# A change to a kernel

A Trainium2 kernel in Tile. Each change is traced through the code before it is run; then its result is given, and at the end why.

## The inputs

From the reference program:

~~~python
D_MODEL = 1024
BATCH = 1
SEQ = 512
DEPTH = 1
CHUNK = 64
POOL_WIDTH = D_MODEL // 2
POOL_GROUPS = 4
POOL_GROUP_DIM = POOL_WIDTH // POOL_GROUPS
POOL_WINDOWS = (2, 4, 8, 16)
CONV_WIDTH = D_MODEL // 2
CONV_K = 31
D_FF = 4 * D_MODEL
IN_COLS = POOL_WIDTH + 2 * CONV_WIDTH + 2 * D_MODEL
EPS = 1e-6
DEPTH_2 = 2
N_A_LAYERS = DEPTH_2 // 2
N_B_LAYERS = DEPTH_2 - N_A_LAYERS
A_HEADS = 8
A_DK = 128
A_DV = 128
A_CONV = 4
A_CHUNK = 64
A_QK = A_HEADS * A_DK
A_V = A_HEADS * A_DV
A_IN = 2 * A_QK + 2 * A_V + 2 * A_HEADS
B_HEADS = 16
B_KV_HEADS = 4
B_GROUP = B_HEADS // B_KV_HEADS
B_DH = 64
B_WINDOW = 128
B_BLOCK = 128
FFN_DIM = 2816
FFN_CONV = 3
_drawn_inputs = setup_inputs
def setup_inputs(seed=0):
    out = dict(first_inputs(seed))
    for name, value in second_inputs(seed + 1).items():
        if name != "x":
            out[name + "_2"] = value
    return out
def setup_inputs(seed=0):
    import zlib
    import numpy as np
    out = dict(_drawn_inputs(seed))
    spreads = {}
    factors = {'conv_ln_b': 5.376,
     'a_onorm_2': 3.128,
     'kv_norm_2': 4.917,
     'kv_b_2': 5.575,
     'b_norm_2': 8.0,
     'b_b_q_2': 8.0,
     'b_b_o_2': 14.699,
     'f_conv_b_2': 4.492,
     'b_sinks_2': 8.0}
    for name, (base, spread) in spreads.items():
        noise = np.random.default_rng([zlib.crc32(name.encode()), seed]).standard_normal(out[name].shape)
        drawn = base * np.exp(spread * noise) if base else spread * noise
        out[name] = __import__('jax').numpy.asarray(drawn.astype(out[name].dtype))
    for name, factor in factors.items():
        out[name] = (out[name] * factor).astype(out[name].dtype)
    return out
~~~

## The kernel

This version passes the check below. Parts that the changes do not touch are left out, as marked.

~~~python
from contextlib import ExitStack
from itertools import chain, islice
import numpy as np
import concourse.bass as bass
import concourse.tile as tile
from concourse import mybir
from concourse._compat import with_exitstack
F32 = mybir.dt.float32
F32R = mybir.dt.float32r
I32 = mybir.dt.int32
AF = mybir.ActivationFunctionType
ALU = mybir.AluOpType
PSUM = bass.MemoryType.PSUM
P = 128
S = 512
D = 1024
NT = D // P
NB = S // P
Q = 32
ROWS = Q + 8
EPS = 1e-6
CONV_K = 31
WINDOWS = (2, 4, 8, 16)
FH = 2816
NH = FH // P
HEADS = 8
NEG = -1.0e30
def _stream(w, order=None):
    k, m = w.shape[0] // P, w.shape[1] // P
    t = w.reshape(k, P, m, P).transpose(2, 0, 1, 3)
    if order is not None:
        t = t[np.asarray(order)]
    t = t.reshape(k * m // 8, 8, P, P).transpose(0, 2, 1, 3)
    return np.ascontiguousarray(t.reshape(k * m // 8, P, 8 * P))
def _col(v):
    return v.reshape(-1, P).T
def _taps(w):
    k, c = w.shape
    return w.reshape(k, c // P, P).transpose(2, 1, 0).reshape(P, -1)
EARLY = 12
W_IN_ORDER = [c for j in range(4) for c in (4 + j, 8 + j)] + [
    c for j in range(8) for c in (12 + j, 20 + j)]
W_IN_ORDER[8 + EARLY:8 + EARLY] = range(4)
A_IN_ORDER = [c for h in range(8) for c in (8 + h, h, 16 + h)] + list(range(24, 32))
F_UP_ORDER = [c for j in range(NH) for c in (j, NH + j)]
O_PHASES = 16, 32
O_ORDER = [(m, k) for m in range(NT) for k in range(4)] + [(m, k) for k in range(4, NT) for m in range(3)] + [
    (m, k) for m in range(3, NT) for k in range(4, NT)]
HALVES = slice(0, S // 2), slice(S // 2, S)
SPLIT = 24
AHEAD = 7
VECS = {}
NA, NBB = 14, 7
XLEAD = 1
SD = 6, 11, 14
GROUP = 4
STAGES = ("mixer1", "mlp1", "delta", "ffn0", "attn", "ffn1", "final")
def _pack(i):
    f = {k: np.asarray(v) for k, v in i.items()}
    vecs = {
        "pool_scale": _col(f["pool_scale"][0]),
        "conv_w": _taps(f["conv_w"][0]),
        "conv_b": _col(f["conv_b"][0]),
        "ln_g": _col(f["conv_ln_g"][0]),
        "ln_b": _col(f["conv_ln_b"][0]),
        "g_mix_post": _col(f["norm_mix_post"][0]),
        "g_mlp_pre": _col(f["norm_mlp_pre"][0]),
        "g_mlp_post": _col(f["norm_mlp_post"][0]),
        "a_norm": _col(f["a_norm_2"][0]),
        "a_conv": _taps(f["a_conv_w_2"][0]),
        "a_onorm": _col(f["a_onorm_2"][0]),
        "kv_norm": _col(f["kv_norm_2"]),
        "kv_bk": _col(f["kv_b_2"][:256]),
        "b_norm": _col(f["b_norm_2"][0]),
        "bq": _col(_qperm(f["b_b_q_2"][0])),
        "bo": _col(f["b_b_o_2"][0]),
        "f_norm0": _col(f["f_norm_2"][0]),
        "f_norm1": _col(f["f_norm_2"][1]),
        "f_conv0": _taps(f["f_conv_w_2"][0]),
        "f_conv1": _taps(f["f_conv_w_2"][1]),
        "f_b0": _col(f["f_conv_b_2"][0]),
        "f_b1": _col(f["f_conv_b_2"][1]),
        "final": _col(f["final_norm_2"]),
    }
    o = 0
    for k, v in vecs.items():
        VECS[k] = (o, v.shape[1])
        o += v.shape[1]
    a = {"vecs": np.ascontiguousarray(np.concatenate(list(vecs.values()), axis=1))}
    a["first"] = np.ascontiguousarray(_col(f["norm_mix_pre"][0]))
    a["xT"] = np.ascontiguousarray(f["x"][0].T.reshape(NT, P, S))
    a["w_in"] = _stream(f["w_in"][0], W_IN_ORDER)
    a["pool_w"] = np.ascontiguousarray(f["pool_w"][0].transpose(1, 0, 2).reshape(P, 4 * P))
    a["w_pool_out"] = _stream(f["w_pool_out"][0])
    a["w_conv_out"] = _stream(f["w_conv_out"][0])
    a["w_o"] = _stream(f["w_o"][0])
    a["w_up"] = _stream(f["w_up"][0])
    wd = f["w_down"][0]
    a["w_down0"] = _stream(wd[:2048])
    a["w_down1"] = _stream(wd[2048:])
    cnt = np.zeros((P, 64), np.float32)
    for g, w in enumerate(WINDOWS):
        cnt[:, g * 16:g * 16 + w] = 1.0 / np.arange(1, w + 1, dtype=np.float32)
    a["cnt"] = cnt
    a["ident"] = np.eye(P, dtype=np.float32)
    w = f["a_w_in_2"][0]
    a["a_w_in"] = _stream(w[:, :4096], A_IN_ORDER)
    ba = np.zeros((D, P), np.float32)
    ba[:, :16] = w[:, 4096:]
    a["a_w_ba"] = _stream(ba)
    a["a_rows"] = np.ascontiguousarray(np.broadcast_to(
        np.concatenate([f["a_A_log_2"][0], f["a_dt_bias_2"][0]])[None], (P, 16)))
    wo = f["a_w_out_2"][0]
    a["a_w_out0"] = _stream(wo[:D // 2])
    a["a_w_out1"] = _stream(wo[D // 2:])
    for n in range(2):
        a[f"f_up{n}"] = _stream(f["f_w_up_2"][n], F_UP_ORDER)
        a[f"f_down{n}"] = _stream(f["f_w_down_2"][n])
    a["kw"] = _stream(f["kv_w_2"][:, :256])
    a["vw"] = np.ascontiguousarray(f["kv_w_2"][:, 256:].reshape(2, 4, P, 256).transpose(0, 2, 1, 3).reshape(2, P, 1024))
    a["vb"] = np.ascontiguousarray(np.broadcast_to(f["kv_b_2"][None, 256:], (P, 256)))
    a["wq"] = _stream(_qperm(f["b_w_q_2"][0]))
    a["wo"] = _stream(np.concatenate([_qperm(f["b_w_o_2"][0].T).T[k * P:k * P + P, m * P:m * P + P]
                                      for m, k in O_ORDER], axis=1))
    so = _qperm(np.repeat(f["b_sinks_2"][0], 64))[::64]
    a["sinks"] = np.ascontiguousarray(np.broadcast_to(so[None], (P, 16)))
    dist = np.arange(P)[:, None] + P - np.arange(2 * P)[None, :]
    a["dist"] = np.where((dist >= 0) & (dist < P), -dist, NEG).astype(np.float32)
    i = np.arange(P)
    a["tri"] = (i[:, None] <= i[None, :]).astype(np.float32)
    a["negtri"] = np.where(i[:, None] <= i[None, :], 0.0, NEG).astype(np.float32)
    return a
def _qperm(w):
    idx = []
    for base in (0, 8):
        for j in range(4):
            for h in (base + j, base + 4 + j):
                idx.extend(range(h * 64, h * 64 + 64))
    return w[..., np.asarray(idx)]
class OutProj:
    LEAD = 3
    def __init__(self, net, src, xs, done):
        self.net, self.xs, self.done, self.k = net, xs, done, 0
        self.kt = len(xs)
        self.st = net.stream(src, self.kt)
        self.ps = None
    def grow(self, aux=0):
        self.ps = [self.net.acc() for _ in range(self.LEAD)] + [self.net.aux() for _ in range(aux)]
    def head(self, upto):
        if self.ps is None:
            self.grow()
        while self.k < upto:
            for m, ps in enumerate(self.ps):
                self.net.mm3(ps, self.st(m, self.k), self.xs[self.k], self.k == 0, self.k == self.kt - 1)
                yield
            self.k += 1
    def rest(self):
        for _ in self.head(self.kt):
            pass
        for m, ps in enumerate(self.ps):
            self.done(m, ps)
        for m in range(len(self.ps), NT):
            self.done(m, self.net.lin(self.st, m, self.xs))
class Net:
    def __init__(self, ctx, tc, a, out, stages):
        self.tc, self.nc, self.a, self.out, self.stages = tc, tc.nc, a, out, stages
        e = ctx.enter_context
        self.cp = e(tc.tile_pool(name="cp", bufs=1))
        self.wp = e(tc.tile_pool(name="wp", bufs=3))
        self.xp = e(tc.tile_pool(name="xp", bufs=NT))
        self.hp = e(tc.tile_pool(name="hp", bufs=52))
        self.ctx = ctx
        self.tp = e(tc.tile_pool(name="tp", bufs=6))
        self.sp = e(tc.tile_pool(name="sp", bufs=12))
        self.dp = e(tc.tile_pool(name="dp", bufs=4, space=bass.MemoryType.DRAM))
# ... lines 176 to 180 left out
    def name(self, s):
        self.n += 1
        return f"{s}{self.n}"
    def const(self, src, dt=F32):
        t = self.cp.tile(list(src.shape), dt, name=self.name("c"))
        self.nc.sync.dma_start(out=t, in_=src)
        return t
    def hconst(self, src):
        t = self.hid()[:, :src.shape[1]]
        self.nc.sync.dma_start(out=t, in_=src)
        return t
    def hid(self, dt=F32):
        return self.hp.tile([P, S], dt, tag="hid", name=self.name("h"))
    def tmp(self, dt=F32):
        return self.tp.tile([P, S], dt, tag="tmp", name=self.name("t"))
    def small(self, w=NB):
        return self.sp.tile([P, w], F32, tag="sm", name=self.name("s"))
    def acc(self):
        return self.ps.tile([P, S], F32, tag="mm", name=self.name("m"))
    def aux(self):
        return self.pa.tile([P, S], F32, tag="aux", name=self.name("a"))
    def vec(self, name, j=0):
        if name is None:
            return self.first[:, j:j + 1]
        o, _ = VECS[name]
        return self.vecs[:, o + j:o + j + 1]
    def weights(self, src, cols=8 * P):
        nc = self.nc
        raw = self.wp.tile([P, 8 * P], F32, tag="wr", name=self.name("wr"), bufs=3)[:, :cols]
        wh = self.wp.tile([P, 8 * P], F32R, tag="wh", name=self.name("wh"))[:, :cols]
        wl = self.wp.tile([P, 8 * P], F32R, tag="wl", name=self.name("wl"))[:, :cols]
        p = self.tc.cur_priority
        self.marks.append(p)
        with self.tc.high_priority(offset=p - self.marks[max(0, len(self.marks) - self.lead)]):
            nc.sync.dma_start(out=raw, in_=src)
            nc.scalar.copy(out=wh, in_=raw)
            nc.vector.tensor_tensor(out=wl, in0=raw, in1=wh.bitcast(F32), op=ALU.subtract)
        return wh, wl
    def later(self, step):
        p = self.tc.cur_priority
        self.slot = max(self.slot, p) + step
        return self.tc.high_priority(offset=p - self.slot)
    def stream(self, src, kt, units=()):
        units = dict(enumerate(units))
        def block(m, k):
            b = m * kt + k
            u, o = divmod(b, 8)
            if u not in units:
                units[u] = self.weights(src[u])
            wh, wl = units[u]
            return wh[:, o * P:(o + 1) * P], wl[:, o * P:(o + 1) * P]
        return block
    def mm3(self, ps, w, x, start, stop):
        nc = self.nc
        nc.tensor.matmul(ps, lhsT=w[0], rhs=x[0], start=start, stop=False)
        nc.tensor.matmul(ps, lhsT=w[0], rhs=x[1], start=False, stop=False)
        nc.tensor.matmul(ps, lhsT=w[1], rhs=x[0], start=False, stop=stop)
    def lin_steps(self, st, m, xs, done):
        ps = self.acc()
        n = len(xs)
        for k in range(n):
            self.mm3(ps, st(m, k), xs[k], k == 0, k == n - 1)
            if k == n - 1:
                done(ps)
            yield
    def lin(self, st, m, xs):
        got = []
        for _ in self.lin_steps(st, m, xs, got.append):
            pass
        return got[0]
    @staticmethod
    def weave(*jobs):
        jobs = [[g, n, 0] for g, n in jobs]
        while jobs:
            j = min(jobs, key=lambda t: (t[2] + 0.5) / t[1])
            j[2] += 1
            if next(j[0], jobs) is jobs:
                jobs.remove(j)
    def split(self, src, hi, lo, scale=None):
        nc = self.nc
        if scale is None:
            nc.scalar.copy(out=hi, in_=src)
            nc.vector.tensor_tensor(out=lo, in0=src, in1=hi.bitcast(F32), op=ALU.subtract)
        else:
            nc.scalar.activation(out=hi, in_=src, func=AF.Copy, scale=scale)
            nc.vector.scalar_tensor_tensor(out=lo, in0=src, scalar=scale, in1=hi.bitcast(F32),
                                           op0=ALU.mult, op1=ALU.subtract)
        return hi, lo
    def xsplit(self, k, src, scale):
        hi = self.xp.tile([P, S], F32R, tag="xh", name=self.name("xh"))
        lo = self.xp.tile([P, S], F32R, tag="xl", name=self.name("xl"))
        return self.split(src, hi, lo, scale)
    def hsplit(self, src, scale=None):
        return self.split(src, self.hid(F32R), self.hid(F32R), scale)
    def rsqrt(self, v, e=None):
        nc = self.nc
        y, t = self.small(v.shape[1]), self.small(v.shape[1])
        nc.vector.tensor_scalar(out=y.bitcast(I32), in0=v.bitcast(I32), scalar1=-0.5,
                                scalar2=float(0x5F3759DF), op0=ALU.mult, op1=ALU.add)
        for _ in range(3):
            if e is None:
# ... lines 282 to 290 left out
    def colsum(self, x):
        ps = self.aux()
        for b in range(NB):
            self.nc.tensor.matmul(ps[:, b:b + 1], lhsT=x[:, b * P:(b + 1) * P], rhs=self.ones[:, 0:1],
                                  start=True, stop=True)
        return ps[:, :NB]
    def bcast(self, y, copy=True):
        nc = self.nc
        dg = self.tmp()
        for b in range(NB):
            nc.vector.tensor_scalar(out=dg[:, b * P:(b + 1) * P], in0=self.ident, scalar1=y[:, b:b + 1],
                                    scalar2=None, op0=ALU.mult)
        ps = self.aux()
        nc.tensor.matmul(ps, lhsT=self.ones, rhs=dg, start=True, stop=True)
        if not copy:
            return ps
        R = self.tp.tile([P, S], F32, tag="R", name=self.name("R"), bufs=2)
        nc.scalar.copy(out=R, in_=ps)
        return R
    def sumsq(self, acc, src):
        nc = self.nc
        if acc is None:
            acc = self.tp.tile([P, S], F32, tag="sq", name=self.name("sq"), bufs=2)
            nc.scalar.activation(out=acc, in_=src, func=AF.Square)
            return acc
        t = self.tmp()
        nc.scalar.activation(out=t, in_=src, func=AF.Square)
        nc.vector.tensor_tensor(out=acc, in0=acc, in1=t, op=ALU.add)
        return acc
    def rms(self, acc, n, copy=True):
        v = self.small()
        self.nc.vector.tensor_scalar(out=v, in0=self.colsum(acc), scalar1=1.0 / n, scalar2=EPS,
                                     op0=ALU.mult, op1=ALU.add)
        y = self.rsqrt(v)
        return y, self.bcast(y, copy)
    def setup(self):
        nc, a = self.nc, self.a
        self.vecs = self.cp.tile(list(a["vecs"].shape), F32, name="vecs")
        self.x = [self.hid() for _ in range(NT)]
        self.first = self.cp.tile([P, NT], F32, name="first")
        nc.sync.dma_start(out=self.first, in_=a["first"])
        self.ahead = self.weights(a["w_in"][0])
        for k in range(NT):
            nc.sync.dma_start(out=self.x[k], in_=a["xT"][k])
            if k == XLEAD:
                self.marks = [self.tc.cur_priority] * self.lead
        nc.sync.dma_start(out=self.vecs, in_=a["vecs"])
        self.ident = self.const(a["ident"])
        self.cnt = self.const(a["cnt"])
        self.ones = self.cp.tile([P, P], F32, name="ones")
        nc.gpsimd.memset(self.ones, 1.0)
    def prenorm(self, gain):
        sq, xs = None, []
        for k in range(NT):
            xs.append(self.xsplit(k, self.x[k], self.vec(gain, k)))
        for k in range(NT):
            sq = self.sumsq(sq, self.x[k])
        return xs, self.rms(sq, D)
    def lin_split(self, st, kt, xs, done):
        blocks = [(m, k) for m in range(NT) for k in range(kt)]
        mixed = blocks[-SPLIT][0] if blocks[-SPLIT][1] else None
        ps = {}
        def step(m, k, c):
            key = m, c.start if m == mixed else 0
            if key not in ps:
                ps[key] = self.acc()
            x = xs[k]
            self.mm3(ps[key][:, c], st(m, k), (x[0][:, c], x[1][:, c]), k == 0, k == kt - 1)
            if k == kt - 1:
                done(m, ps[key], c)
        for m, k in blocks[:-SPLIT]:
            for c in HALVES if m == mixed else (slice(0, S),):
                step(m, k, c)
        for c in HALVES:
# ... lines 365 to 367 left out
    def fold(self, sq, src, c, first):
        nc = self.nc
        if first:
            nc.scalar.activation(out=sq[:, c], in_=src, func=AF.Square)
            return
        t = self.tmp()
        nc.scalar.activation(out=t[:, c], in_=src, func=AF.Square)
        nc.vector.tensor_tensor(out=sq[:, c], in0=sq[:, c], in1=t[:, c], op=ALU.add)
    def half_rms(self, sq, i):
        nc = self.nc
        ps, h = self.aux(), S // 2
        for j in range(2):
            nc.tensor.matmul(ps[:, j:j + 1], lhsT=self.blk(sq, 2 * i + j), rhs=self.ones[:, 0:1],
                             start=True, stop=True)
        v = self.small(2)
        nc.vector.tensor_scalar(out=v, in0=ps[:, 0:2], scalar1=1.0 / D, scalar2=EPS, op0=ALU.mult, op1=ALU.add)
        y = self.rsqrt(v)
        dg = self.tmp()
        for j in range(2):
            nc.vector.tensor_scalar(out=self.blk(dg, j), in0=self.ident, scalar1=y[:, j:j + 1], scalar2=None,
                                    op0=ALU.mult)
        nc.tensor.matmul(ps[:, h:], lhsT=self.ones, rhs=dg[:, :h], start=True, stop=True)
        return ps[:, h:]
    def begin(self, gain, heads=()):
# ... lines 392 to 397 left out
        R = []
        next(steps)
        for i in range(2):
            next(steps, None)
            R.append(self.half_rms(sq, i))
        xs = [(self.xp.tile([P, S], F32R, tag="xh", name=self.name("xh")),
               self.xp.tile([P, S], F32R, tag="xl", name=self.name("xl"))) for _ in range(NT)] if gain else []
        pss = [self.acc() for _ in heads]
        for i, c in enumerate(HALVES):
            for k in range(NT):
# ... lines 408 to 410 left out
                if gain:
                    hi, lo = self.split(x, xs[k][0][:, c], xs[k][1][:, c], self.vec(gain, k))
                    for (st, m), ps in zip(heads, pss):
                        self.mm3(ps[:, c], st(m, k), (hi, lo), k == 0, k == NT - 1)
        if not gain:
            return
# ... lines 417 to 420 left out
    def mixer1(self):
        nc, a = self.nc, self.a
        xs, (_, R) = self.prenorm(None)
# ... lines 424 to 442 left out
        def gate(j):
            pg = self.lin(st, 8 + j + (4 if j >= EARLY else 0), xs)
            t = self.hid()
            nc.vector.tensor_tensor(out=t, in0=pg, in1=R, op=ALU.mult)
            nc.scalar.activation(out=t, in_=t, func=AF.Sigmoid)
            gates.append(t)
# ... lines 449 to 473 left out
        M = self.aux()
# ... lines 475 to 499 left out
        sq = self.tp.tile([P, S], F32, tag="sq", name=self.name("sq"), bufs=2)
        ys = [self.hid() for _ in range(NT)]
        def done(m, ps, c):
            self.fold(sq, ps[:, c], c, m == 0)
            nc.scalar.activation(out=ys[m][:, c], in_=ps[:, c], func=AF.Copy, scale=self.vec("g_mix_post", m))
        self.carry = self.lin_split(st, NT, merged, done), sq, ys
    def mlp1(self):
        nc, a = self.nc, self.a
        st = self.stream(a["w_up"], NT)
        xs, (_, R), pss = self.begin("g_mlp_pre", [(st, m) for m in range(3)])
# ... lines 510 to 524 left out
        sq = self.tp.tile([P, S], F32, tag="sq", name=self.name("sq"), bufs=2)
        def done(m, ps, c):
            t = part[m][:, c]
            nc.vector.tensor_tensor(out=t, in0=ps[:, c], in1=t, op=ALU.add)
            self.fold(sq, t, c, m == 0)
            nc.scalar.activation(out=t, in_=t, func=AF.Copy, scale=self.vec("g_mlp_post", m))
# ... lines 531 to 533 left out
    def sized(self, w, tag, bufs, dt=F32):
        return self.sp.tile([P, w], dt, tag=tag, name=self.name(tag), bufs=bufs)
    def conv4(self, ps, R, c, u=None):
# ... lines 537 to 547 left out
        return out
    def blk(self, t, b):
        return t[:, b * P:(b + 1) * P]
    def transpose4(self, src):
        ps = self.aux()
        for b in range(NB):
            self.nc.tensor.transpose(self.blk(ps, b), self.blk(src, b), self.ident)
        return ps
    def c4(self, t):
        return t[:, :P].rearrange("p (b c) -> p b c", c=Q)
    def quads(self):
        for q in range(0, P, Q):
            yield slice(q, q + Q)
    def mm4(self, lhs, rhs, k=slice(0, P), m=slice(0, P), n=slice(0, P)):
        ps = self.aux()
        o = slice(0, m.stop - m.start)
        for b in range(NB):
            self.nc.tensor.matmul(self.blk(ps, b)[o, n], lhsT=self.blk(lhs, b)[k, m], rhs=self.blk(rhs, b)[k, n],
                                  start=True, stop=True)
        return ps
    def rep(self, t, p=slice(0, P)):
        return t[p].unsqueeze(1).to_broadcast([p.stop - p.start, NB, t.shape[1]])
    def v4(self, t):
        return t[:, :S].rearrange("p (b c) -> p b c", c=P)
    def spill(self, t):
        d = self.dp.tile([P, S], F32, tag="spill", name=self.name("spill"), bufs=8)
        self.nc.sync.dma_start(out=d, in_=t)
        return d
    def unspill(self, d):
        t = self.hid()
        self.nc.sync.dma_start(out=t, in_=d)
        return t
    def delta_scalars(self, ps, y):
        nc, a = self.nc, self.a
        V, A = nc.vector, nc.scalar
        col = lambda n: self.cp.tile([P, NB, n], F32, name=self.name("d"))
# ... lines 584 to 590 left out
        V.tensor_scalar(out=t, in0=ba[:, :, 0:8], scalar1=-1.0, scalar2=80.0, op0=ALU.mult, op1=ALU.min)
        A.activation(out=t, in_=t, func=AF.Exp)
        V.tensor_scalar(out=t, in0=t, scalar1=1.0, scalar2=None, op0=ALU.add)
        V.reciprocal(out=beta, in_=t)
        rows = self.const(a["a_rows"])
        na = self.cp.tile([P, 8], F32, name="na")
        A.activation(out=na, in_=rows[:, 0:8], func=AF.Exp)
        yield
        z, e, u, c, sp = col(8), col(8), col(8), col(8), col(8)
        V.tensor_tensor(out=z, in0=ba[:, :, 8:16], in1=self.rep(rows[:, 8:16]), op=ALU.add)
        A.activation(out=e, in_=z, func=AF.Abs)
        A.activation(out=e, in_=e, func=AF.Exp, scale=-1.0)
        V.tensor_scalar(out=u, in0=e, scalar1=1.0, scalar2=None, op0=ALU.add)
        V.scalar_tensor_tensor(out=c, in0=u, scalar=-1.0, in1=e, op0=ALU.add, op1=ALU.subtract)
        V.reciprocal(out=sp, in_=u)
        V.tensor_tensor(out=c, in0=c, in1=sp, op=ALU.mult)
        A.activation(out=u, in_=u, func=AF.Ln)
        V.scalar_tensor_tensor(out=sp, in0=z, scalar=0.0, in1=u, op0=ALU.max, op1=ALU.add)
        V.tensor_tensor(out=sp, in0=sp, in1=c, op=ALU.subtract)
        g = col(8)
        V.scalar_tensor_tensor(out=g, in0=sp, scalar=-1.0, in1=self.rep(na), op0=ALU.mult, op1=ALU.mult)
        yield
        ps = self.aux()
# ... lines 614 to 621 left out
        A.activation(out=egl, in_=gl, func=AF.Exp)
        A.activation(out=egc, in_=gc, func=AF.Exp)
        V.tensor_tensor(out=ekl, in0=gl, in1=gc, op=ALU.subtract)
        A.activation(out=ekl, in_=ekl, func=AF.Exp)
        V.tensor_scalar(out=neg, in0=egc, scalar1=-1.0, scalar2=None, op0=ALU.mult)
# ... lines 627 to 632 left out
        A.copy(out=rows[0:ROWS], in_=pr[0:ROWS])
        lo = slice(Q, ROWS)
        V.tensor_tensor(out=rows[lo], in0=pr[lo], in1=rows[lo].bitcast(F32), op=ALU.subtract)
        ngc = col(8)
        V.tensor_scalar(out=ngc, in0=gc, scalar1=-1.0, scalar2=None, op0=ALU.mult)
        self.d = dict(ngc=ngc, beta=beta, egc=egc, ekl=ekl, egl=egl, neg=neg, rows=rows)
    def decay(self, h):
        pg = self.aux()
        self.nc.tensor.matmul(pg, lhsT=self.blk(self.sel[h // 4], h % 4), rhs=self.d["rows"], start=True, stop=False)
        self.nc.tensor.matmul(pg, lhsT=self.identr, rhs=self.negtri, start=False, stop=True)
        E = self.hid()
        for b in range(NB):
            self.nc.scalar.activation(out=self.blk(E, b), in_=self.blk(pg, b), func=AF.Exp,
                                      bias=self.d["ngc"][:, b, h:h + 1])
        return E
    def delta_fill(self, st, xs, R, start):
        for u in range(start, 3 * HEADS):
            yield from self.lin_steps(st, u, xs, lambda ps, u=u: self.projected(u, ps, R))
        yield from self.delta_gate(st, range(HEADS), xs, R)
    def projected(self, u, ps, R, scaled=None):
        h, i = divmod(u, 3)
        self.heads[h]["kqv"[i]] = self.conv4(ps, R, (8, 0, 16)[i] + h, scaled)
    def delta_a(self, h):
        nc, d, s = self.nc, self.d, self.heads[h]
        V, A = nc.vector, nc.scalar
        yield
        ss, junk = self.small(8), self.tmp()
        pk, kT = self.transpose4(s["k"]), self.hid()
        for b in range(NB):
            A.activation(out=self.blk(junk, b), in_=self.blk(pk, b), func=AF.Square, accum_out=ss[:, b:b + 1])
        A.copy(out=kT, in_=pk)
# ... lines 664 to 668 left out
        V.tensor_scalar(out=v, in0=ss, scalar1=EPS, scalar2=None, op0=ALU.add)
# ... lines 670 to 672 left out
        A.copy(out=vT, in_=self.transpose4(s["v"]))
# ... lines 674 to 685 left out
        E = self.decay(h)
        self.heads[h] = dict(E=E, k=s["k"], kd=kT, vb=vT, q=s["q"], x=x, z=z, rk=rk, rq=r[:, 4:8])
        yield
    def delta_b(self, h):
        nc, s = self.nc, self.heads[h]
        V = nc.vector
        LT, E = self.hid(), s["E"]
# ... lines 693 to 710 left out
    def delta_solve(self, g):
        nc = self.nc
        V = nc.vector
        src, dst = self.scr[g]
        n, m, h = GROUP * 4 * NB, Q // 2, S // Q
        L, W = [self.hid(), self.hid()], self.hid()
# ... lines 717 to 740 left out
        for i in range(2):
            k = slice(i * m // 2, (i + 1) * m // 2)
            nc.scalar.copy(out=L3[i][rows(0), 1], in_=W3[rows(1), k])
            V.tensor_copy(out=L3[i][rows(0), 0], in_=W3[rows(0), k])
            nc.sync.dma_start(out=dst.rearrange("h b d (u j) i -> u (h b d) j i", u=2)[i],
                              in_=L[i][rows(0)].rearrange("p (j i) -> p j i", i=Q))
        TT = self.hid()
# ... lines 748 to 751 left out
    def delta_merge(self, g):
        nc = self.nc
        V, A, T = nc.vector, nc.scalar, nc.tensor
        hs = [self.heads[GROUP * g + i] for i in range(GROUP)]
        n = GROUP * NB
        q = list(self.quads())
        top, bot = slice(0, 64), slice(64, P)
        cq = lambda t: t.rearrange("p (n c) -> p n c", c=Q)
        at = lambda i: (hs[i // NB], i % NB)
        TTc, Tc, M = self.inv[g], self.hid(), self.hid()
        V.transpose(out=Tc, in_=TTc)
# ... lines 763 to 767 left out
        for k, t in enumerate(T64):
            for i in range(2):
                A.copy(out=t[q[i], :, i * Q:(i + 1) * Q], in_=half(Tq[q[i]], k))
        for s in hs:
            s["TT"] = s["LT"]
# ... lines 773 to 775 left out
        for i in range(n):
            s, b = at(i)
            for k in (0, 2):
                T.matmul(p[q[k], i * Q:(i + 1) * Q], lhsT=self.v4(s["LT"])[q[k], b, q[k + 1]], rhs=Tq[q[k], i],
                         start=True, stop=True)
        A.copy(out=M[q[1]], in_=p[q[0]])
        V.tensor_copy(out=M[q[3]], in_=p[q[2]])
        yield
        for i, s in enumerate(hs):
            for d in range(4):
                o, t = s["t4"][q[d], :, q[d]], TTq[q[d], i * NB:(i + 1) * NB]
                if d % 2:
                    A.copy(out=o, in_=t)
                else:
                    V.tensor_copy(out=o, in_=t)
        p, r = self.aux(), self.aux()
        for i in range(n):
            c = slice(i * Q, (i + 1) * Q)
            T.matmul(p[q[0], c], lhsT=TTq[q[1], i], rhs=Mq[q[1], i], start=True, stop=True)
            T.matmul(r[q[2], c], lhsT=Mq[q[3], i], rhs=TTq[q[3], i], start=True, stop=True)
        for k, t in enumerate(T64):
            A.copy(out=t[q[1], :, 0:Q], in_=half(cq(p)[q[0]], k))
        yield
        for i in range(n):
            T.matmul(r[q[0], i * Q:(i + 1) * Q], lhsT=Mq[q[1], i], rhs=TTq[q[1], i], start=True, stop=True)
        for i, s in enumerate(hs):
            for k, f in ((0, A.copy), (2, V.tensor_copy)):
                f(out=s["t4"][q[k], :, q[k + 1]], in_=cq(r)[q[k], i * NB:(i + 1) * NB])
        yield
        c64 = lambda t: t.rearrange("p (n c) -> p n c", c=64)
        Ms = [None] * GROUP
        def left(h, i, p):
            s, b = at(h * NB + i)
            T.matmul(p[top, i], lhsT=self.v4(s["LT"])[top, b, bot], rhs=T64[h // 2][top, i], start=True, stop=True)
        def right(h, i, p):
            s, b = at(h * NB + i)
            T.matmul(p[bot, i], lhsT=Ms[h][bot, i], rhs=s["t4"][bot, b, bot], start=True, stop=True)
        for h in range(0, GROUP + 2, 2):
            pl, pr = (self.aux() if h < GROUP else None), (self.aux() if h else None)
# ... lines 815 to 819 left out
            if h < GROUP:
                M = self.hid()
                A.copy(out=M[bot], in_=pl[top])
                Ms[h] = c64(M)
            if h:
                for i in range(2):
                    V.tensor_copy(out=hs[h - 2 + i]["t4"][top, :, bot], in_=c64(pr)[bot, i * NB:(i + 1) * NB])
            yield
    def delta_c(self, h):
        nc, d, s = self.nc, self.d, self.heads[h]
        V, A = nc.vector, nc.scalar
        O = s["q"]
        state = None
        for n in range(NB):
            B = lambda t: self.blk(s[t], n)
            p = self.aux()
            w = B("vb")
            if n:
                nc.tensor.matmul(p[:, 3 * P:], lhsT=B("k"), rhs=state, start=True, stop=True)
                V.scalar_tensor_tensor(out=w, in0=p[:, 3 * P:], scalar=d["neg"][:, n, h:h + 1], in1=w,
                                       op0=ALU.mult, op1=ALU.add)
                nc.tensor.matmul(p[:, P:2 * P], lhsT=B("q"), rhs=state, start=True, stop=True)
                yield
            nc.tensor.matmul(p[:, 0:P], lhsT=B("TT"), rhs=w, start=True, stop=True)
            A.activation(out=w, in_=p[:, 0:P], func=AF.Copy, scale=s["x"][:, n:n + 1])
            yield
            new = B("kd")
            if n < NB - 1:
                nc.tensor.matmul(p[:, 3 * P:], lhsT=new, rhs=w, start=True, stop=True)
            nc.tensor.matmul(p[:, 2 * P:3 * P], lhsT=B("AT"), rhs=w, start=True, stop=True)
            if n < NB - 1:
                if n:
# ... lines 852 to 855 left out
                state = new
            o = self.blk(O, n)
            A.copy(out=o, in_=p[:, 2 * P:3 * P])
            if n:
                V.scalar_tensor_tensor(out=o, in0=p[:, P:2 * P], scalar=d["egc"][:, n, h:h + 1], in1=o,
                                       op0=ALU.mult, op1=ALU.add)
            yield
    def delta_d(self, h):
        nc, s = self.nc, self.heads[h]
        V, A = nc.vector, nc.scalar
        O = s["q"]
        so, c, t, junk = self.small(), self.small(), self.small(), self.tmp()
        for b in range(NB):
            A.activation(out=self.blk(junk, b), in_=self.blk(O, b), func=AF.Square, accum_out=so[:, b:b + 1])
        V.tensor_scalar(out=c, in0=s["rq"], scalar1=P ** -0.5, scalar2=None, op0=ALU.mult)
        V.tensor_tensor(out=t, in0=c, in1=c, op=ALU.mult)
        V.tensor_tensor(out=t, in0=t, in1=so, op=ALU.mult)
        V.tensor_scalar(out=t, in0=t, scalar1=1.0 / P, scalar2=EPS, op0=ALU.mult, op1=ALU.add)
        r = self.rsqrt(t)
        V.tensor_tensor(out=r, in0=r, in1=c, op=ALU.mult)
        for b in range(NB):
            V.tensor_scalar(out=self.blk(O, b), in0=self.blk(O, b), scalar1=r[:, b:b + 1], scalar2=None, op0=ALU.mult)
        yield
        oT = s["k"]
        A.copy(out=oT, in_=self.transpose4(O))
        yield
        self.heads[h] = oT
    def delta_gate(self, st, hs, xs, R):
        nc = self.nc
        for h in hs:
            def done(ps, h=h):
                g, t = self.tmp(), self.hid()
                nc.vector.tensor_tensor(out=g, in0=ps, in1=R, op=ALU.mult)
                nc.scalar.activation(out=t, in_=g, func=AF.Silu)
                self.gates[h] = t
            yield from self.lin_steps(st, 24 + h, xs, done)
    def delta_begin(self):
        nc, a = self.nc, self.a
        A = nc.scalar
        st = self.stream(a["a_w_in"], NT)
        xs, (y, R), pss = self.begin("a_norm", [(self.stream(a["a_w_ba"], NT), 0), (st, 0), (st, 1)])
        bar = self.hid()
        A.copy(out=bar[0:16, :], in_=pss[0][0:16, :])
        ps = self.aux()
        us = [self.hid() for _ in range(AHEAD)]
        def scaled(u, p):
            nc.vector.tensor_tensor(out=us[u], in0=p, in1=R, op=ALU.mult)
# ... lines 903 to 905 left out
        self.identr = self.cp.tile([P, P], F32R, name="identr")
        A.copy(out=self.identr, in_=self.ident)
        self.sel = [self.hid(F32R) for _ in range(2)]
        for i, t in enumerate(self.sel):
# ... lines 910 to 912 left out
        self.negtri = self.hid(F32R)
        t = self.hconst(a["negtri"])
        for b in range(NB):
            A.copy(out=self.blk(self.negtri, b), in_=t)
        def scalars():
            for b in range(NB):
                nc.tensor.transpose(ps[:, b * 16:(b + 1) * 16], bar[0:16, b * P:(b + 1) * P], self.ident[0:16, 0:16])
            yield from self.delta_scalars(ps, y)
        def more():
            for u in range(2, AHEAD):
                yield from self.lin_steps(st, u, xs, lambda p, u=u: scaled(u, p))
        self.weave((more(), NT * (AHEAD - 2)), (scalars(), 5))
        self.inv = [None] * (HEADS // GROUP)
        self.scr = [[self.dp.tile([GROUP, NB, 4, Q, Q], F32, tag="scr", name=self.name("scr")) for _ in range(2)]
# ... lines 927 to 931 left out
    def delta(self):
        nc, a = self.nc, self.a
        V, A = nc.vector, nc.scalar
        if self.begun is None:
            self.delta_begin()
        st, xs, R = self.begun
        self.gates = [None] * HEADS
        os = [None] * HEADS
        def gated(hs):
            for h in hs:
                t = self.gates[h]
                V.tensor_tensor(out=t, in0=t, in1=self.heads[h], op=ALU.mult)
                os[h] = self.hsplit(t, self.vec("a_onorm"))
                yield
        def done(j, ps):
            V.tensor_tensor(out=self.x[j], in0=ps, in1=self.x[j], op=ALU.add)
        def unit(u):
            if u < 3 * HEADS:
                return self.lin_steps(st, u, xs, lambda ps: self.projected(u, ps, R))
            return self.delta_gate(st, [u - 3 * HEADS], xs, R)
        def first():
            so = self.stream(self.a["a_w_out0"], NT // 2)
            for m in range(NT):
                yield from self.lin_steps(so, m, os[:4], lambda ps, m=m: done(m, ps))
# ... lines 956 to 958 left out
        K = lambda n: (chain(*(unit(next(kqv)) for _ in range(n))), n * NT)
        G = lambda n: (chain(*(unit(next(gate)) for _ in range(n))), n * NT)
        H = lambda n: (islice(half, n), n)
        join = lambda *jobs: (chain(*(j[0] for j in jobs)), sum(j[1] for j in jobs))
        a, b, c = self.delta_a, self.delta_b, self.delta_c
        w = self.weave
        self.x = [self.spill(t) for t in self.x]
        C = lambda h: (c(h), 11)
        D = lambda *hs: (chain(*(self.delta_d(h) for h in hs)), 2 * len(hs))
        A = lambda *jobs: (chain(*jobs), sum(5 if j.__name__ == "delta_a" else 2 for j in jobs))
# ... lines 969 to 998 left out
    def ffn(self, i):
        nc, a = self.nc, self.a
        V, A = nc.vector, nc.scalar
        xs, (_, R) = self.prenorm(f"f_norm{i}")
        st = self.stream(a[f"f_up{i}"], NT)
        hs = []
        def conv3(ps, c, tag):
            u, y = self.tmp(), self.tmp()
            w = [self.vec(f"f_conv{i}", 3 * c + t) for t in range(3)]
            V.tensor_tensor(out=u, in0=ps, in1=R, op=ALU.mult)
            A.activation(out=y, in_=u, func=AF.Identity, scale=w[2], bias=self.vec(f"f_b{i}", c))
            for d in range(1, 3):
                V.scalar_tensor_tensor(out=y[:, d:], in0=u[:, :S - d], scalar=w[2 - d], in1=y[:, d:],
                                       op0=ALU.mult, op1=ALU.add)
            return y
        for j in range(NH):
# ... lines 1015 to 1017 left out
            V.tensor_tensor(out=u, in0=u, in1=g, op=ALU.mult)
            hs.append(self.hsplit(u))
        st = self.stream(a[f"f_down{i}"], NH)
        if i:
            sq = self.tp.tile([P, S], F32, tag="sq", name=self.name("sq"), bufs=2)
            def done(m, ps, c):
                x = self.x[m][:, c]
                V.tensor_tensor(out=x, in0=ps[:, c], in1=x, op=ALU.add)
                self.fold(sq, x, c, m == 0)
            self.carry = self.lin_split(st, NH, hs, done), sq
            return
        for j in range(NT):
            ps = self.lin(st, j, hs)
            V.tensor_tensor(out=self.x[j], in0=ps, in1=self.x[j], op=ALU.add)
    def attn(self):
        nc, a = self.nc, self.a
        V, A, T = nc.vector, nc.scalar, nc.tensor
        kx = [self.hsplit(self.x[k], self.vec("kv_norm", k)) for k in range(NT)]
        xs, (y, R) = self.prenorm("b_norm")
        st = self.stream(a["kw"], NT)
        kT = []
        for j in range(2):
            ps = self.lin(st, j, kx)
            t = self.hid()
            V.tensor_tensor(out=t, in0=ps, in1=R, op=ALU.mult)
            V.tensor_scalar(out=t, in0=t, scalar1=self.vec("kv_bk", j), scalar2=0.125, op0=ALU.add, op1=ALU.mult)
            kT.append(t)
        vb = self.hconst(a["vb"])
        sinks = self.const(a["sinks"])
        dist = self.hconst(a["dist"])
        vw = [self.weights(a["vw"][i]) for i in range(2)]
        v = []
        for b in range(NB):
            ps = self.acc()[:, :256]
            for k in range(NT):
                w = [t[:, (k % 4) * 256:(k % 4 + 1) * 256] for t in vw[k // 4]]
                x0, x1 = self.blk(kx[k][0], b), self.blk(kx[k][1], b)
                T.matmul(ps, lhsT=x0, rhs=w[0], start=k == 0, stop=False)
                T.matmul(ps, lhsT=x0, rhs=w[1], start=False, stop=False)
                T.matmul(ps, lhsT=x1, rhs=w[0], start=False, stop=k == NT - 1)
            t = self.hid()[:, :256]
            V.scalar_tensor_tensor(out=t, in0=ps, scalar=y[:, b:b + 1], in1=vb, op0=ALU.mult, op1=ALU.add)
            v.append(t)
        def bias(i):
            t = self.hid()
            for hh in range(2):
                h = 8 * (i // 4) + (i % 4) + 4 * hh
                A.activation(out=t[:, hh * 256:(hh + 1) * 256], in_=dist, func=AF.Copy,
                             scale=float(np.float32(2.0 ** (-8.0 * (h + 1) / 16))))
            return t
        def keys(t):
            got = []
            for hh in range(2):
                own = slice(64 * hh, 64 * hh + 64)
                hi, lo = self.hid(F32R), self.hid(F32R)
                for r in (slice(0, 64), slice(64, P)):
                    A.copy(out=hi[r], in_=t[own])
                for r in (slice(0, 64), slice(64, P)):
                    V.tensor_tensor(out=lo[r], in0=t[own], in1=hi[own].bitcast(F32), op=ALU.subtract)
                got.append((hi, lo))
            return got
        st = self.stream(a["wq"], NT)
        self.pairs = [None] * NT
        os = [None] * NT
        st_o, ps = self.stream(a["wo"], 1), {}
        def project(lo, hi):
            for b in range(lo, hi):
                m, k = O_ORDER[b]
                if m not in ps:
                    ps[m] = self.acc()
                self.mm3(ps[m], st_o(b, 0), os[k], k % 4 == 0, k % 4 == 3)
                if k == 3:
                    V.scalar_tensor_tensor(out=self.x[m], in0=ps.pop(m), scalar=self.vec("bo", m), in1=self.x[m],
                                           op0=ALU.add, op1=ALU.add)
                if k == 7:
                    V.tensor_tensor(out=self.x[m], in0=ps.pop(m), in1=self.x[m], op=ALU.add)
                yield
        for i in range(NT + 2):
            jobs = []
            if i < NT:
                jobs.append((self.attn_q(st, i, xs, R), 8))
            if 0 <= i - 1 < NT:
                if i % 4 == 1:
                    kk = keys(kT[i // 4])
                jobs.append((self.attn_a(i - 1, kk, bias(i - 1), sinks), NA))
            if 0 <= i - 2 < NT:
                jobs.append((self.attn_b(i - 2, v, os), NBB))
            if i >= NT:
                n = [0, *O_PHASES][i - NT:i - NT + 2]
                jobs.append((project(*n), n[1] - n[0]))
            self.weave(*jobs)
        for _ in project(O_PHASES[-1], len(O_ORDER)):
            pass
    def attn_q(self, st, j, xs, R):
        V, A = self.nc.vector, self.nc.scalar
        def done(ps):
            q, b = self.tmp(), self.vec("bq", j)
            V.tensor_tensor(out=q, in0=ps, in1=R, op=ALU.mult)
            top, bot = slice(0, 64), slice(64, P)
            self.pairs[j] = self.hid(F32R), self.hid(F32R)
            for t, own, other in zip(self.pairs[j], (top, bot), (bot, top)):
                A.activation(out=t[own], in_=q[own], func=AF.Identity, bias=b[own])
                V.scalar_tensor_tensor(out=t[other], in0=q[own], scalar=b[own], in1=t[own].bitcast(F32),
                                       op0=ALU.add, op1=ALU.subtract)
        return self.lin_steps(st, j, xs, done)
    def attn_a(self, j, kt, bias, sinks):
        nc, q = self.nc, self.pairs[j]
        V, A, T = nc.vector, nc.scalar, nc.tensor
        m, den, es = self.small(8), self.small(8), self.small(8)
        s = [self.hid() for _ in range(NB)]
        for b2 in range(0, NB, 2):
            p = [self.aux(), self.aux()]
            for b in (b2, b2 + 1):
                lo = 0 if b else P
                for hh in range(2):
                    for t in range(2):
                        T.matmul(p[hh][:, (b - b2) * 256 + lo:(b - b2) * 256 + 256], lhsT=self.blk(q[hh], b),
                                 rhs=kt[hh][t][:, (b - 1) * P + lo:(b + 1) * P], start=t == 0, stop=t == 1)
            yield
            for b in (b2, b2 + 1):
                lo = 0 if b else P
                for hh in range(2):
                    c = slice(256 * hh + lo, 256 * hh + 256)
                    V.tensor_tensor_reduce(out=s[b][:, c], in0=p[hh][:, (b - b2) * 256 + lo:(b - b2) * 256 + 256],
                                           in1=bias[:, c], scale=1.0, scalar=NEG, op0=ALU.add, op1=ALU.max,
                                           accum_out=m[:, 2 * b + hh:2 * b + hh + 1])
                yield
        sk = sinks[:, 2 * j:2 * j + 2].unsqueeze(1).to_broadcast([P, NB, 2])
        m4, e4 = (t.rearrange("p (b c) -> p b c", c=2) for t in (m, es))
        V.tensor_tensor(out=m4, in0=m4, in1=sk, op=ALU.max)
        V.tensor_tensor(out=e4, in0=sk, in1=m4, op=ALU.subtract)
        V.tensor_scalar(out=m, in0=m, scalar1=-1.0, scalar2=None, op0=ALU.mult)
        A.activation(out=es, in_=es, func=AF.Exp)
        yield
        for b in range(NB):
            lo = 0 if b else P
            for hh in range(2):
                i = 2 * b + hh
                c = slice(256 * hh + lo, 256 * hh + 256)
                A.activation(out=s[b][:, c], in_=s[b][:, c], func=AF.Exp, bias=m[:, i:i + 1],
                             accum_out=den[:, i:i + 1])
            yield
        V.tensor_tensor(out=den, in0=den, in1=es, op=ALU.add)
        V.reciprocal(out=den, in_=den)
        for b in range(NB):
            lo = 0 if b else P
            for hh in range(2):
                r, t = den[:, 2 * b + hh:2 * b + hh + 1], s[b][:, 256 * hh + lo:256 * hh + 256]
                if not b:
                    A.activation(out=t, in_=t, func=AF.Copy, scale=r)
                else:
                    V.tensor_scalar(out=t, in0=t, scalar1=r, scalar2=None, op0=ALU.mult)
            if b % 2:
                yield
        self.pairs[j] = s
    def attn_b(self, j, v, os):
        nc = self.nc
        V, A, T = nc.vector, nc.scalar, nc.tensor
        s = self.pairs[j]
        po = self.aux()
        w = self.tp.tile([P, 2, 2 * NB - 1, P], F32, tag="pT", name=self.name("pT"), bufs=1)
        def turn(b):
            pt = self.aux()
            p4 = pt.rearrange("p (h k c) -> p h k c", h=2, k=2)
            lo = 0 if b else 1
            for hh in range(2):
                for kb in range(lo, 2):
                    T.transpose(p4[:, hh, kb], s[b][:, 256 * hh + P * kb:256 * hh + P * kb + P], self.ident)
            A.copy(out=w[:, :, 2 * b - 1 + lo:2 * b + 1], in_=p4[:, :, lo:])
        def values(b):
            n = 2 if b < NB - 1 else 1
            for hh in range(2):
                kv = 2 * (j // 4) + hh
                T.matmul(po[64 * hh:64 * hh + 64, b * P:(b + n) * P], lhsT=v[b][:, kv * 64:kv * 64 + 64],
                         rhs=w[:, hh, 2 * b:2 * b + n], start=b == 0, stop=b == NB - 1)
        for b in range(NB):
            turn(b)
            yield
        yield
        for b in (0, 2, 1, 3):
            values(b)
        yield
        os[j] = self.hsplit(po)
        yield
    def ffn0(self):
        self.ffn(0)
    def ffn1(self):
        self.ffn(1)
    def final(self):
# ... lines 1207 to 1210 left out
        for i, c in enumerate(HALVES):
            next(steps, None)
            R = self.half_rms(sq, i)
            for k in range(0, NT, 4):
                t = self.wp.tile([P, 8 * P], F32, tag="wr", name=self.name("o"), bufs=3)
                t = t.rearrange("p (k s) -> p k s", s=S // 2)
                for j in range(4):
                    nc.vector.scalar_tensor_tensor(out=t[:, j], in0=self.x[k + j][:, c], scalar=self.vec("final", k + j),
                                                   in1=R, op0=ALU.mult, op1=ALU.mult)
                    if j % 2:
                        nc.sync.dma_start(out=self.out[k + j - 1:k + j + 1, :, c].rearrange("k p s -> p k s"),
                                          in_=t[:, j - 1:j + 1])
    def run(self):
        self.setup()
        for group in (("mixer1", "mlp1"), ("delta",), ("ffn0",), ("attn",), ("ffn1", "final")):
# ... lines 1226 to 1229 left out
            pool = self.tc.tile_pool
# ... lines 1231 to 1240 left out
def net(ctx: ExitStack, tc: tile.TileContext, a, out, stages=STAGES):
    Net(ctx, tc, a, out, stages).run()
def kernel(**inputs):
# ... lines 1244 to 1248 left out
    for name, v in packed.items():
        arrays["in_" + name] = v
        aps[name] = nc.dram_tensor("in_" + name, v.shape, mybir.dt.from_np(v.dtype), kind="ExternalInput").ap()
    out = nc.dram_tensor("out_0", (NT, P, S), F32, kind="ExternalOutput").ap()
    with tile.TileContext(nc) as tc:
        net(tc, aps, out)
    r = run_bass_kernel_spmd(nc, [arrays], core_ids=[0])
    got = r.results[0]["out_0"]
    return np.ascontiguousarray(got.reshape(D, S).T).reshape(1, S, D)
~~~

## The check

Each version is built for the chip and then run in the instruction-level simulator with its race detector on. The run must end, and the outputs must be finite and agree with the reference within bounds. A version can fail by a data race, a semaphore race, a deadlock, NaN or inf, wrong values, a read of memory that it has not written, or a refusal by the build. The simulator fills memory that was never written with NaN and refuses most reads of bytes that still belong to an earlier tile. Tile gives a tile its slot at its first write; tiles of one tag take their slots in the order in which the code first writes them, while other ready work may be reordered; a deadlock over slots is found when the kernel is built.

## Change 1, to the kernel above

~~~diff
--- before.py
+++ after.py
@@ -55,6 +55,8 @@
 SD = 6, 11, 14
 GROUP = 4
 STAGES = ("mixer1", "mlp1", "delta", "ffn0", "attn", "ffn1", "final")
+def _exponent(j, hh):
+    return 4 * (j // 4) + j % 4 // 2 + 2 * hh
 def _pack(i):
     f = {k: np.asarray(v) for k, v in i.items()}
     vecs = {
@@ -102,6 +104,7 @@
     for g, w in enumerate(WINDOWS):
         cnt[:, g * 16:g * 16 + w] = 1.0 / np.arange(1, w + 1, dtype=np.float32)
     a["cnt"] = cnt
+    a["pow"] = np.repeat(2.0 ** np.array([[_exponent(j, n) for j in range(NT)] for n in range(2)]), 64, 0).astype(np.float32)
     a["ident"] = np.eye(P, dtype=np.float32)
     w = f["a_w_in_2"][0]
     a["a_w_in"] = _stream(w[:, :4096], A_IN_ORDER)
@@ -1058,24 +1061,13 @@
             t = self.hid()[:, :256]
             V.scalar_tensor_tensor(out=t, in0=ps, scalar=y[:, b:b + 1], in1=vb, op0=ALU.mult, op1=ALU.add)
             v.append(t)
-        def bias(i):
-            t = self.hid()
-            for hh in range(2):
-                h = 8 * (i // 4) + (i % 4) + 4 * hh
-                A.activation(out=t[:, hh * 256:(hh + 1) * 256], in_=dist, func=AF.Copy,
-                             scale=float(np.float32(2.0 ** (-8.0 * (h + 1) / 16))))
-            return t
-        def keys(t):
-            got = []
-            for hh in range(2):
-                own = slice(64 * hh, 64 * hh + 64)
-                hi, lo = self.hid(F32R), self.hid(F32R)
-                for r in (slice(0, 64), slice(64, P)):
-                    A.copy(out=hi[r], in_=t[own])
-                for r in (slice(0, 64), slice(64, P)):
-                    V.tensor_tensor(out=lo[r], in0=t[own], in1=hi[own].bitcast(F32), op=ALU.subtract)
-                got.append((hi, lo))
-            return got
+        base = self.hid()
+        for n in range(2):
+            A.activation(out=base[:, n * 256:(n + 1) * 256], in_=dist, func=AF.Copy,
+                         scale=float(np.float32(2.0 ** (-8.0 * (n + 1) / 16))))
+        self.pow = self.hconst(a["pow"])
+        self.bq = self.small(NT)
+        V.tensor_tensor(out=self.bq, in0=self.pow, in1=self.vecs[:, VECS["bq"][0]:VECS["bq"][0] + NT], op=ALU.mult)
         st = self.stream(a["wq"], NT)
         self.pairs = [None] * NT
         os = [None] * NT
@@ -1097,9 +1089,7 @@
             if i < NT:
                 jobs.append((self.attn_q(st, i, xs, R), 8))
             if 0 <= i - 1 < NT:
-                if i % 4 == 1:
-                    kk = keys(kT[i // 4])
-                jobs.append((self.attn_a(i - 1, kk, bias(i - 1), sinks), NA))
+                jobs.append((self.attn_a(i - 1, kT[(i - 1) // 4], base[:, (i - 1) % 2 * 256:(i - 1) % 2 * 256 + 256], sinks), NA))
             if 0 <= i - 2 < NT:
                 jobs.append((self.attn_b(i - 2, v, os), NBB))
             if i >= NT:
@@ -1111,14 +1101,10 @@
     def attn_q(self, st, j, xs, R):
         V, A = self.nc.vector, self.nc.scalar
         def done(ps):
-            q, b = self.tmp(), self.vec("bq", j)
-            V.tensor_tensor(out=q, in0=ps, in1=R, op=ALU.mult)
-            top, bot = slice(0, 64), slice(64, P)
-            self.pairs[j] = self.hid(F32R), self.hid(F32R)
-            for t, own, other in zip(self.pairs[j], (top, bot), (bot, top)):
-                A.activation(out=t[own], in_=q[own], func=AF.Identity, bias=b[own])
-                V.scalar_tensor_tensor(out=t[other], in0=q[own], scalar=b[own], in1=t[own].bitcast(F32),
-                                       op0=ALU.add, op1=ALU.subtract)
+            q, b = self.tmp(), self.bq[:, j:j + 1]
+            V.scalar_tensor_tensor(out=q, in0=ps, scalar=self.pow[:, j:j + 1], in1=R, op0=ALU.mult, op1=ALU.mult)
+            self.pairs[j] = self.hid()
+            A.activation(out=self.pairs[j], in_=q, func=AF.Identity, bias=b)
         return self.lin_steps(st, j, xs, done)
     def attn_a(self, j, kt, bias, sinks):
         nc, q = self.nc, self.pairs[j]
@@ -1130,16 +1116,16 @@
             for b in (b2, b2 + 1):
                 lo = 0 if b else P
                 for hh in range(2):
-                    for t in range(2):
-                        T.matmul(p[hh][:, (b - b2) * 256 + lo:(b - b2) * 256 + 256], lhsT=self.blk(q[hh], b),
-                                 rhs=kt[hh][t][:, (b - 1) * P + lo:(b + 1) * P], start=t == 0, stop=t == 1)
+                    r = slice(64 * hh, 64 * hh + 64)
+                    T.matmul(p[b - b2][:, 256 * hh + lo:256 * hh + 256], lhsT=self.blk(q, b)[r],
+                             rhs=kt[r, (b - 1) * P + lo:(b + 1) * P], start=True, stop=True)
             yield
             for b in (b2, b2 + 1):
                 lo = 0 if b else P
                 for hh in range(2):
                     c = slice(256 * hh + lo, 256 * hh + 256)
-                    V.tensor_tensor_reduce(out=s[b][:, c], in0=p[hh][:, (b - b2) * 256 + lo:(b - b2) * 256 + 256],
-                                           in1=bias[:, c], scale=1.0, scalar=NEG, op0=ALU.add, op1=ALU.max,
+                    V.tensor_tensor_reduce(out=s[b][:, c], in0=p[b - b2][:, c],
+                                           in1=bias[:, lo:], scale=2.0 ** -_exponent(j, hh), scalar=NEG, op0=ALU.add, op1=ALU.max,
                                            accum_out=m[:, 2 * b + hh:2 * b + hh + 1])
                 yield
         sk = sinks[:, 2 * j:2 * j + 2].unsqueeze(1).to_broadcast([P, NB, 2])
~~~

### Trace

1. The hunks, in order.
- `_exponent(j, hh)`: a new host function, an integer from 0 to 7.
- `a["pow"]`: a new DRAM input, [128, 8] float32.
- `bias` and `keys` go. New: `base` (tag `hid`, 512 columns), `self.pow` (tag `hid`, [128, 8]), `self.bq` (tag `sm`, [128, 8]).
- Loop: `attn_a` receives `kT[(i - 1) // 4]` and a 256-column half of `base`.
- `attn_q.done`: `q` is scaled by `pow`; `self.pairs[j]` is one F32 `hid` tile.
- `attn_a` matmuls: one per (b, hh), operands on partitions `r`, output `p[b - b2]` in place of `p[hh]` (tag `aux`, PSUM).
- `tensor_tensor_reduce`: reads `p[b - b2][:, c]` and `bias[:, lo:]`, `scale` is `2.0 ** -_exponent(j, hh)`.

2. Do the slopes agree with the old ones? The old slope of head `h = 8 * (j // 4) + j % 4 + 4 * hh` is 2^(-(h+1)/2). The new one is 2^(-(j % 2 + 1)/2) times 2^(-e).
- j = 0, hh = 0: h = 0, old exponent -0.5; e = 0, new -0.5.
- j = 3, hh = 1: h = 7, old -4; e = 0 + 1 + 2 = 3, new -1 - 3 = -4.
- j = 4, hh = 0: h = 8, old -4.5; e = 4, new -4.5.
- j = 7, hh = 1: h = 15, old -8; e = 4 + 1 + 2 = 7, new -8.
Python reads `j % 4 // 2` as `(j % 4) // 2`. All four agree.

3. The scaling of q. `np.repeat(..., 64, 0)` gives partitions 0-63 the row n = 0 and partitions 64-127 the row n = 1, which is the head layout of `_qperm`. `q = ps * pow * R` and `bq = pow * bq` give 2^e times the old query. The reduce needs (2^e qk + base) times 2^(-e), that is `scale` applied after `op0`. The Trainium skill does not say where `scale` enters, so this point stays open. A masked entry is about -1e30 times 2^(-8) at the smallest, still far below any score.

4. Keys and bias columns. `kT[j // 4]` holds kv heads 2(j // 4) and 2(j // 4) + 1 on partitions 0-63 and 64-127; the removed `keys` took `t[own]` with the same slice as `r`. The old index `i // 4` at i = 1 and i = 5 equals `(i - 1) // 4`. `bias[:, lo:]` has 128 columns at b = 0 and 256 otherwise, as has `c`. `kT` is written by the two V lines of the key loop before any score matmul.

5. Operand legality. `lhsT=self.blk(q, b)[r]` is [64, 128] F32 and `rhs=kt[r, ...]` is [64, 128 or 256] F32; both start at partition 0 for hh = 0 and at 64 for hh = 1, which are allowed tile rows. The output is at most 256 columns, inside one bank. The new `scalar_tensor_tensor` has one PSUM input, `ps`, and its SBUF operands start at partition 0. The removed blocks wrote only their own tiles, so their waits guarded nothing that remains.

6. Does `self.bq` starve the `sm` tag? The pool has `bufs=12`. `self.bq` is written before the loop and last read in `attn_q(7)` at i = 7. `attn_a` takes `m, den, es`, three slots, and reads all three for the last time inside the same generator; `weave` drains it within one trip. The printed `rms` and `rsqrt` lines took `v`, `y`, `t` earlier, and `y` is last read in the `v` loop. Tile gives slots from the free pool at the first write. One slot is pinned, eleven turn over, three are needed per trip. No cycle forms.

7. The `hid` tag, 52 slots. Added for the stage: `base`, `self.pow`. Removed: four key tiles, one `bias` tile per trip, one of two `pairs` tiles. Demand falls.

8. PSUM writes of the score matmuls. `self.aux()` is [128, 512] F32, 2048 bytes a partition, one whole bank. Before the change `p[hh]` received only matmuls with 128 contraction rows. After it, the first trip (j = 0, b2 = 0) issues:
- b = 0, hh = 0: rows 0-63, `p[0][:, 128:256]`
- b = 0, hh = 1: rows 64-127, `p[0][:, 384:512]`
- b = 1, hh = 0: rows 0-63, `p[1][:, 0:256]`
- b = 1, hh = 1: rows 64-127, `p[1][:, 256:512]`
For b2 = 2, `lo` is 0: b = 2 fills both halves of the new `p[0]`, b = 3 both halves of `p[1]`. Every j up to 7 repeats this. Each output covers 128 partitions, all four quadrants.

9. Can the hh = 0 and hh = 1 matmuls be in the bank together? They are neighbours in the TensorE queue, with no `yield` between them. The row tile follows the operands' start partition, so the first runs on row tile 0 and the second on row tile 64. The Trainium skill, "TensorE: Matmul & The Clock Gate", states that matmuls start and end in program order but that those in distinct row groups run concurrently, a few nanoseconds apart. The Trainium skill, "PSUM — Partial Sum Buffer", states that different row tiles may not access one bank at the same time, that software must synchronise them, and that two such writes into one bank and quadrant raise the collision error. Tile gives two TensorE instructions queue order only, which does not cover these two row tiles in one bank and quadrant; separate PSUM tiles would keep them apart. Both matmuls read `q` and `kt`, so the waits of the first serve the second, and no instruction of another engine stands between them. The columns are disjoint, but the bank is the unit. Nothing orders the pair: a bank conflict.

10. Does any line close it? `start=True, stop=True` only sets accumulation flags. The second `start` clears the written-bits of the bank and not the data, and nothing accumulates afterwards, so the flags alone are harmless. With the old index `p[hh]` the two row tiles went to two live tiles and two banks; the new index `p[b - b2]` puts them in one. How the builder treats this pair is not shown in the printed lines.

11. Reads of `p`. The reduce reads `p[b - b2][:, c]`, which at b = 0 is 128:256 and 384:512, the written columns. No unwritten PSUM byte is read, and Tile orders VectorE after TensorE on the bank.

12. Weighing. Indices, slopes, slots and written ranges close. The place of `scale` in step 3 is open and could give wrong values only at the end of the run. The row-tile pair of step 9 occurs on every schedule, first at j = 0, b = 0 in `p[0]`, and is met earlier. The forecast is a failure by a PSUM bank conflict between the hh = 0 and hh = 1 score matmuls.

Verdict before the run: it fails with a data race (chance of passing: 10 in 100).

### Result

The version failed with a data race.

~~~text
PsumBankConflict: PSUM bank conflict (core 0): PE WRITE(a1966_11496) and the earlier PE WRITE(a1966_11496) both use PSUM bank 4, partitions 0-31, and nothing orders them: the earlier instruction is PE instruction #6285 and engine PE is only synchronized with PE instructions through #6276. PSUM collision: two Tensor Engine matmuls from different row tiles (stationary operands at SBUF partitions 0 and 64, tiling mode 64x128) write the same PSUM bank quadrant (partitions 0-127 and 0-127) without ordering. The PE array runs different row tiles of one tiling mode concurrently; on trn2 this is NRT error 1004 (PSUM_COLLISION) at 4 or more fp32 columns per matmul and silently wrong sums at 1-2 columns.
Prior Instruction I-11498 :  PE Matmult wait:S[Activation_49]>=904 out=[dt.float32@a1966_11496_set+128:[[512, 128], [1, 128]]] in=[dt.float32@h1927_11284_set:[[512, 64], [1, 128]], dt.float32@h1958_11487_set:[[512, 64], [1, 128]]] start_tensor_calc=True stop_tensor_calc=True tile_size=(64, 128) tile_position=(0, 0) 
Current Instruction I-11499 :  PE Matmult out=[dt.float32@a1966_11496_set+384:[[512, 128], [1, 128]]] in=[dt.float32@h1927_11284_set+32768:[[512, 64], [1, 128]], dt.float32@h1958_11487_set+32768:[[512, 64], [1, 128]]] start_tensor_calc=True stop_tensor_calc=True tile_size=(64, 128) tile_position=(64, 0)  update:S[PE_49]+=10
~~~

## Trying a fix

Step 9 found this: I-11498 (`hh = 0`, `+128`, tile position (0, 0)) and I-11499 (`hh = 1`, `+384`, (64, 0)) share `a1966_11496`, bank 4, unordered. Each row tile needs its own bank, so the matmul and reduce must index by `hh`.

~~~diff
--- before.py
+++ after.py
@@ -1118,5 +1118,5 @@
                 for hh in range(2):
                     r = slice(64 * hh, 64 * hh + 64)
-                    T.matmul(p[b - b2][:, 256 * hh + lo:256 * hh + 256], lhsT=self.blk(q, b)[r],
+                    T.matmul(p[hh][:, (b - b2) * 256 + lo:(b - b2) * 256 + 256], lhsT=self.blk(q, b)[r],
                              rhs=kt[r, (b - 1) * P + lo:(b + 1) * P], start=True, stop=True)
             yield
@@ -1125,5 +1125,5 @@
                 for hh in range(2):
                     c = slice(256 * hh + lo, 256 * hh + 256)
-                    V.tensor_tensor_reduce(out=s[b][:, c], in0=p[b - b2][:, c],
+                    V.tensor_tensor_reduce(out=s[b][:, c], in0=p[hh][:, (b - b2) * 256 + lo:(b - b2) * 256 + 256],
                                            in1=bias[:, lo:], scale=2.0 ** -_exponent(j, hh), scalar=NEG, op0=ALU.add, op1=ALU.max,
                                            accum_out=m[:, 2 * b + hh:2 * b + hh + 1])
~~~

All matmuls into `p[0]` now use row tile 0 and all into `p[1]` row tile 64, in two live tiles and so two banks. The reduce reads the same 128 or 256 columns, and slot demand stays two `aux` tiles per `b2`. The remaining risk is the place of `scale` in the reduce, open since step 3: the first run stopped before any value was compared. Passing is likely. Chance of passing: 88 in 100.

The patched version passed the check.

The pass confirms the cause in the simulator and compares the values with `scale` in place; the patched version was not run on a chip. The patch cures the fault: the `hh` pair may still overlap, now in two banks. It gives up only the layout of one PSUM tile per block `b`. The two hunks belong together, since the reduce must read where the matmul writes. The "must" of the try is too strong, since indexing by `hh` is not the only mend. Another place is the allocation: one `aux` tile for each `(b, hh)`, at the price of more slots; this was not run, and the slot count of that pool is on left-out lines.

## Why change 1 failed

The rule that decides the case comes from the Trainium skill, "PSUM — Partial Sum Buffer": different row tiles may not access one bank at the same time, and software must synchronise them. The collision error that it reports for two such writes is for one bank and one quadrant, and here both matmuls write all four quadrants. Before the change the score matmuls took operands on all 128 partitions, so no second row tile existed. By that page a chip would be harmed too, since these matmuls write 128 columns (not run on a chip).

The trace in hindsight. Step 9 decided it, on the columns listed in step 8. One sentence of step 10 is false: "With the old index `p[hh]` the two row tiles went to two live tiles". The old matmuls used all 128 rows, as step 8 says, so there were no two row tiles; the sentence describes the patched version. Step 6 rested partly on left-out lines of `rsqrt`. The builder's treatment of the pair, open in step 10, is settled: it added no wait. The doubt of step 3 on `scale` is settled for the simulator: the patched version keeps that argument and passes.

To carry over. When a change slices matmul operands to different partition ranges, such as 0-63 and 64-127, list the PSUM tile and the quadrants that each matmul writes. Matmuls of different row tiles of one tiling mode that write the same quadrants with no wait or explicit drain between them need separate PSUM banks, even where their columns are disjoint.
